# A change to a kernel

A Trainium2 kernel in Tile for eight cores. Each change is traced through the code before it is run; then its result is given, and at the end why.

## The inputs

From the reference program:

~~~python
D_MODEL = 1024
BATCH = 1
SEQ = 1024
DEPTH = 1
CHUNK = 64
EPS = 1e-6
SB_HEADS = 8
SB_HEAD_DIM = 64
SB_WIDTH = SB_HEADS * SB_HEAD_DIM
SB_BLOCK = 128
DN_HEADS = 4
DN_HEAD_DIM = 128
DN_WIDTH = DN_HEADS * DN_HEAD_DIM
CONV_WIDTH = 4
DN_CHUNK = CHUNK
ADA_SCALE = 0.3
IN_SIZES = [SB_WIDTH] * 4 + [DN_WIDTH] * 4 + [DN_HEADS] * 2 + [D_MODEL] * 2
IN_COLS = sum(IN_SIZES)
IN_SPLITS = [int(s) for s in np.cumsum(IN_SIZES)[:-1]]
kernel_name = "hybrid_stickbreak_gated_deltanet_block"
_drawn_inputs = setup_float32
def setup_float32(seed: int = 0) -> dict:
    key = jax.random.key(0)
    ks = jax.random.split(key, 16)
    f32 = jnp.float32
    D = D_MODEL
    nrm = lambda k, shape, s: jax.random.normal(k, shape, f32) * s
    dt = jnp.exp(jax.random.uniform(ks[10], (DEPTH, DN_HEADS), f32, math.log(1e-3), math.log(1e-1)))
    return {
        "x": nrm(ks[0], (BATCH, SEQ, D), 1.0),
        "c": nrm(ks[1], (BATCH, D), 1.0),
        "ada_w": nrm(ks[2], (DEPTH, D, 3 * D), ADA_SCALE * D ** -0.5),
        "ada_b": nrm(ks[3], (DEPTH, 3 * D), 0.02),
        "norm_g": 1.0 + nrm(ks[4], (DEPTH, D), 0.02),
        "w_in": nrm(ks[5], (DEPTH, D, IN_COLS), D ** -0.5),
        "sb_q_g": 1.0 + nrm(ks[6], (DEPTH, SB_HEAD_DIM), 0.02),
        "sb_k_g": 1.0 + nrm(ks[7], (DEPTH, SB_HEAD_DIM), 0.02),
        "conv_w": nrm(ks[8], (DEPTH, CONV_WIDTH, 3 * DN_WIDTH), CONV_WIDTH ** -0.5),
        "dn_a_log": jnp.log(jax.random.uniform(ks[9], (DEPTH, DN_HEADS), f32, 1.0, 16.0)),
        "dn_dt_bias": dt + jnp.log(-jnp.expm1(-dt)),
        "dn_norm_g": 1.0 + nrm(ks[11], (DEPTH, DN_HEAD_DIM), 0.02),
        "w_branch_sb": nrm(ks[12], (DEPTH, SB_WIDTH, D), SB_WIDTH ** -0.5),
        "w_branch_dn": nrm(ks[13], (DEPTH, DN_WIDTH, D), DN_WIDTH ** -0.5),
        "w_out": nrm(ks[14], (DEPTH, D, D), D ** -0.5),
    }
def setup_float32(seed=0):
    import zlib
    import numpy as np
    out = dict(_drawn_inputs(seed))
    spreads = {}
    factors = {'ada_b': 6.337,
     'norm_g': 8.0,
     'sb_q_g': 8.0,
     'sb_k_g': 8.0,
     'dn_a_log': 6.049,
     'dn_dt_bias': 2.745,
     'dn_norm_g': 8.0}
    for name, (base, spread) in spreads.items():
        noise = np.random.default_rng([zlib.crc32(name.encode()), seed]).standard_normal(out[name].shape)
        drawn = base * np.exp(spread * noise) if base else spread * noise
        out[name] = __import__('jax').numpy.asarray(drawn.astype(out[name].dtype))
    for name, factor in factors.items():
        out[name] = (out[name] * factor).astype(out[name].dtype)
    return out
def setup_inputs():
    return {k: jnp.asarray(v).astype(jnp.bfloat16) for k, v in setup_float32(0).items()}
~~~

## The kernel

This version passes the check below. Parts that the changes do not touch are left out, as marked.

~~~python
import numpy as np
import ml_dtypes
import concourse.bass as bass
from concourse import mybir
F32 = mybir.dt.float32
BF = mybir.dt.bfloat16
AF = mybir.ActivationFunctionType
OP = mybir.AluOpType
AX = mybir.AxisListType
GROUPS = [list(range(8))]
P = 128
def input_shard_spec():
    ax = ("core_a", "core_b", "hbm")
    return {"ada_w": (None, None, ax), "ada_b": (None, ax)}
def _consts():
    i = np.arange(P)
    ident = (i[:, None] == i[None, :]).astype(np.float32)
    masks = []
    for l in range(7):
        b = 1 << l
        same = (i[:, None] // (2 * b)) == (i[None, :] // (2 * b))
        low = ((i[:, None] // b) % 2 == 1) & ((i[None, :] // b) % 2 == 0)
# ... lines 23 to 27 left out
    selk = np.zeros((P, 64), np.float32)
    selk[0:64] = 1.0 / 64
    selq = np.zeros((P, 1), np.float32)
# ... lines 31 to 35 left out
def kernel(tc, ins, outs):
# ... lines 37 to 41 left out
    half = pid % 2
# ... lines 43 to 46 left out
    NB = cbf.shape[1]
    with tc.sbuf_pool(name="sb", bufs=1) as sb, tc.sbuf_pool(name="wk", bufs=2) as wk, \
            tc.psum_pool(name="ps", bufs=1) as psp:
        def psA(shape, dt=F32, name="ps"):
            return psp.tile(shape, dt, tag="bankA", bufs=4, name=name)
        def psZ(shape, dt=F32, name="ps"):
            return psp.tile(shape, dt, tag="bankZ", bufs=2, name=name)
        def psW(shape, dt=F32, name="ps"):
            return psp.tile(shape, dt, tag="bankW", bufs=1, name=name)
        def psC(shape, dt=F32, name="ps"):
            return psp.tile(shape, dt, tag="bankC", bufs=1, name=name)
        def T(shape, dt, name, tag=None):
            return sb.tile(shape, dt, name=name, tag=tag or name)
        ACT = mybir.EngineType.Activation
        SP = mybir.EngineType.SP
        PE = mybir.EngineType.PE
        DVE = mybir.EngineType.DVE
        def gather(dst, src, **pat):
            with tc.collective(replica_groups=GROUPS, shared_outs=[dst], sems=1) as cc:
                (recv,) = cc.sems
                inc = cc.remote_dma_broadcast_einops(dst, src, remote_sem=recv, **pat)
                cc.wait_inc(recv, inc, acquire=[dst])
        AGP = dict(repeat="R p f -> S p R f")
# ... lines 70 to 82 left out
        xt = [T([P, 1024], BF, f"xt{i}") for i in range(9)]
# ... lines 84 to 86 left out
        sm = T([15, P], BF, "sm")
# ... lines 88 to 98 left out
        wdn = T([P, 8, 3, P], BF, "wdn")
        cfs = T([P, 3 * P], F32, "cfs")
        wsb = T([P, 8, 4, 64], BF, "wsb")
# ... lines 102 to 118 left out
        ident = cb[:, 0:P]
        onesb = cb[:, P:2 * P]
        trilb = cb[:, 2 * P:3 * P]
        msk = [cb[:, (3 + l) * P:(4 + l) * P] for l in range(7)]
        sbmask = cb[:, 10 * P:10 * P + 1024]
        selk = cb[:, 18 * P:18 * P + 64]
        selq = cb[:, 18 * P + 64:18 * P + 65]
# ... lines 126 to 128 left out
        eps = T([P, 1], F32, "eps")
        nc.vector.memset(eps[:], 1e-6)
        mhalf = T([P, 8], F32, "mhalf")
# ... lines 132 to 137 left out
        ss = T([P, 10], F32, "ss")
        rs = T([P, 10], F32, "rs")
        nc.vector.memset(ss[:], 1.0)
        mod = T([P, 4, 8], F32, "mod")
        hm = T([P, 8, 516], BF, "hm")
        ho = T([P, 8, 512], BF, "ho")
        hw = T([P, 8, P], BF, "hw")
        def sqstat(eng, i):
            junk = wk.tile([P, 1024], BF, name="junk", tag="w", bufs=2)
            if eng == 0:
                nc.scalar.activation(junk[:], xt[i][:], AF.Square, accum_out=ss[:, i:i + 1])
            else:
                nc.vector.tensor_tensor_reduce(out=junk[:], in0=xt[i][:], in1=xt[i][:], scale=1.0, scalar=0.0,
                                               op0=OP.mult, op1=OP.add, accum_out=ss[:, i:i + 1])
        def rstd(lo, hi):
            nc.scalar.activation(rs[:, lo:hi], ss[:, lo:hi], AF.Ln, bias=eps[:], scale=1.0 / 1024)
            nc.scalar.activation(rs[:, lo:hi], rs[:, lo:hi], AF.Exp, scale=-0.5)
        def prange(m, pst, xs, dst, base, dve=1):
            tp = pst([P, 2, 512], BF, name="tp")
            for kk_ in range(2):
                k = 2 * m + kk_
                for q in range(4):
                    nc.tensor.transpose(tp[:, kk_, q * P:(q + 1) * P], xs[q][:, k * P:(k + 1) * P], ident)
            for kk_ in range(2):
                k = 2 * m + kk_
                if kk_ == 0:
                    nc.vector.tensor_scalar(out=dst[:, k, base:base + 512], in0=tp[:, kk_, :], scalar1=mod[:, 1, k:k + 1],
                                            scalar2=mod[:, 0, k:k + 1], op0=OP.mult, op1=OP.add)
                else:
                    nc.scalar.activation(dst[:, k, base:base + 512], tp[:, kk_, :], AF.Identity, scale=mod[:, 1, k:k + 1], bias=mod[:, 0, k:k + 1])
        xo = T([P, 1024], BF, "xo")
        xhh = T([3, 1024], BF, "xhh")
        gqk = T([64, 1], F32, "gqk")
        gb = T([P, 1024], F32, "gb")
        beta = T([P, 4], F32, "beta")
        av = T([P, 4], F32, "av")
        ea = T([P, 1], F32, "ea")
        t0 = T([P, 4], F32, "t0")
        t1 = T([P, 4], F32, "t1")
        t2 = T([P, 4], F32, "t2")
# ... lines 178 to 181 left out
        E = T([P, 4, P], BF, "E")
        Em = T([P, 4, P], BF, "Em")
        eg = T([P, 512], F32, "eg")
        ec = T([P, 3, 4], F32, "ec")
        pT = [T([P, 516], BF, f"pT{s}") for s in range(3)]
        cT = [T([P, 512], BF, f"cT{s}") for s in range(3)]
        qT, kT, vT = cT
# ... lines 189 to 191 left out
        rk = T([P, 4], F32, "rk")
        rq = T([P, 4], F32, "rq")
        rqh = T([P, 4], F32, "rqh")
        bb = T([P, 4], F32, "bb")
        br = T([P, 4], F32, "br")
        be = T([P, 4], F32, "be")
        kS = T([64, 1024], BF, "kS")
        qS = T([64, 1024], BF, "qS")
        zS = T([P, 8, 64], BF, "zS")
        rqs = T([P, 8], F32, "rqs")
        vzf = T([P, 8, P], BF, "vzf")
        def bc(a):
            return a.unsqueeze(2).broadcast_to([P, 4, P])
# ... lines 205 to 210 left out
        ce = T([P, 8], F32, "ce")
        nc.scalar.activation(ce[:], sm1T[:, 8:16], AF.Exp, scale=-1.0)
        nc.vector.tensor_scalar_add(ce[:], ce[:], 1.0)
        nc.vector.reciprocal(ce[:], ce[:])
        scb = T([P, 8], BF, "scb")
        nc.vector.tensor_mul(scb[:], ce[:], sm1T[:, 8:16])
        mp = psA([P, 3])
        for j in range(3):
            for k in range(8):
                nc.tensor.matmul(mp[:, j:j + 1], ada[:, k, j * P:(j + 1) * P], scb[:, k:k + 1], start=(k == 0), stop=(k == 7))
        mloc = T([P, 3], F32, "mloc")
        nc.vector.tensor_tensor(out=mloc[:], in0=mp[:], in1=sm1T[:, 16:19], op=OP.add)
        mall = T([P, 8, 3], F32, "mall")
        gather(mall[:], mloc[:], **AGP)
        mcol = mall[:].rearrange("p r f -> p (r f)")
        nc.vector.tensor_copy(wzb[0:1, 0, 0:1], mloc[0:1, 0:1])
        late_loads()
        warm = psA([P, 384], name="warm")
        for k in range(12):
            nc.tensor.matmul(warm[:], ident, ada[:, k % 8, :], start=True, stop=True)
        sqstat(0, 0)
        sqstat(1, 1)
        sqstat(0, 2)
        sqstat(1, 3)
        rstd(0, 4)
        for i in (0, 1, 3):
            nc.vector.tensor_scalar_mul(xt[i][:], xt[i][:], rs[:, i:i + 1])
        nc.gpsimd.tensor_scalar(out=xt[2][:], in0=xt[2][:], scalar1=rs[:, 2:3], scalar2=0.0, op0=OP.mult, op1=OP.add)
        junkh = wk.tile([3, 1024], BF, name="junkh", tag="w", bufs=2)
        nc.scalar.activation(junkh[:], xh[:], AF.Square, accum_out=ss[0:3, 9:10])
        rstd(9, 10)
        nc.vector.tensor_copy(mod[:, 0, :], mcol[:, 0:8])
        nc.vector.scalar_tensor_tensor(out=mod[:, 1, :], in0=mcol[:, 8:16], scalar=1.0, in1=ng, op0=OP.add, op1=OP.mult)
        for m in range(4):
            prange(m, psA, xt[0:4], hm, 4)
        nc.vector.tensor_scalar_mul(xhh[:], xh[:], rs[0:3, 9:10])
        nc.vector.tensor_scalar_mul(mod[:, 2:4, :], mod[:, 0:2, :], halfm[:])
        zbs = []
        for g in range(2):
            zb = psZ([P, 2, 136], name="zb")
            for c in range(2):
                cc_ = 2 * g + c
                for k in range(8):
                    nc.tensor.matmul(zb[:, c, :], hm[:, k, 4 + P * cc_:4 + P * (cc_ + 1)], wzb[:, k, :], start=(k == 0), stop=(k == 7))
            zbs.append(zb)
        tph = psW([P, 8, 4], BF)
        for k in range(8):
            nc.tensor.transpose(tph[:, k, 0:3], xhh[:, k * P:(k + 1) * P], ident[0:3, 0:3])
        smq = psC([P, 16], BF)
        nc.tensor.transpose(smq[:, 0:15], sm[:], ident[0:15, 0:15])
        smT = T([P, 15], F32, "smT")
        nc.vector.tensor_copy(smT[:], smq[:, 0:15])
        dg = T([P, 12, P], BF, "dg")
        for s in (1, 0, 2):
            for j in range(4):
                n = 3 * j + s
                nc.gpsimd.tensor_scalar(out=dg[:, n, :], in0=ident, scalar1=smT[:, n:n + 1], scalar2=0.0, op0=OP.mult, op1=OP.add)
        for g in range(2):
            nc.vector.tensor_copy(zf[:, 2 * g:2 * g + 2, :], zbs[g][:])
        ba = zf[:, :, 128:136]
        nc.vector.tensor_copy(beta[:], ba[:, :, bass.ds(head, 1)].rearrange("p c o -> p (c o)"))
        nc.vector.tensor_copy(av[:], ba[:, :, bass.ds(head + 4, 1)].rearrange("p c o -> p (c o)"))
        nc.gpsimd.tensor_copy(adf[:], adt[:])
        pps = {}
        def proj(s):
            pp = psA([P, 512])
            for k in range(8):
                nc.tensor.matmul(pp[:], wdn[:, k, s, :], hm[:, k, 4:516], start=(k == 0), stop=(k == 7))
            pps[s] = pp
        def pcopy(s):
            nc.vector.tensor_copy(pT[s][:, 4:516], pps[s][:])
        def conv(s):
            cp = psA([P, 512])
            for j in range(4):
                nc.tensor.matmul(cp[:], dg[:, 3 * j + s, :], pT[s][:, 1 + j:513 + j], start=(j == 0), stop=(j == 3))
            pps[s] = cp
        def act(s):
            sg = wk.tile([P, 512], F32, name="sgc", tag="t512", bufs=3)
            nc.scalar.activation(sg[:], pps[s][:], AF.Tanh, scale=0.5)
            nc.vector.scalar_tensor_tensor(out=cT[s][:], in0=sg[:], scalar=1.0, in1=pps[s][:], op0=OP.add, op1=OP.mult)
        proj(1)
        nc.scalar.activation(beta[:], beta[:], AF.Exp, scale=-1.0)
        nc.scalar.activation(ea[:], adf[:, 0:1], AF.Exp)
        nc.vector.tensor_scalar_add(av[:], av[:], adf[:, 1:2])
        nc.vector.tensor_scalar_mul(t0[:], av[:], -1.0)
        nc.vector.tensor_tensor(out=t0[:], in0=t0[:], in1=av[:], op=OP.min)
        nc.scalar.activation(t1[:], t0[:], AF.Exp)
        for k in range(8):
            nc.vector.tensor_scalar(out=hm[:, k, 1:4], in0=tph[:, k, 0:3], scalar1=mod[:, 3, k:k + 1],
                                    scalar2=mod[:, 2, k:k + 1], op0=OP.mult, op1=OP.add)
        nc.vector.tensor_scalar_add(t2[:], t1[:], 1.0)
        nc.scalar.activation(t3[:], t2[:], AF.Ln)
        nc.scalar.preload_act_table_set("exp_and_others")
        sqstat(0, 4)
        sqstat(0, 5)
        pcopy(1)
        halo = psC([P, 3, 4])
        for s in range(3):
            for k in range(8):
                nc.tensor.matmul(halo[:, s, 0:3], wdn[:, k, s, :], hm[:, k, 1:4], start=(k == 0), stop=(k == 7))
        proj(0)
        nc.vector.tensor_scalar_add(t0[:], t2[:], -1.0)
        nc.vector.tensor_sub(t0[:], t1[:], t0[:])
        nc.vector.reciprocal(t2[:], t2[:])
        nc.vector.tensor_mul(t0[:], t0[:], t2[:])
        for s in (1, 0, 2):
            nc.vector.tensor_copy(pT[s][:, 1:4], halo[:, s, 0:3])
        conv(1)
        nc.vector.tensor_add(t3[:], t3[:], t0[:])
        nc.vector.scalar_tensor_tensor(out=t3[:], in0=av[:], scalar=0.0, in1=t3[:], op0=OP.max, op1=OP.add)
        nc.vector.tensor_scalar(out=ld[:], in0=t3[:], scalar1=ea[:], scalar2=-1.0, op0=OP.mult, op1=OP.mult)
        for c in range(4):
            nc.vector.tensor_scalar_mul(trl[:, c, :], trif, ld[:, c:c + 1])
        trlf = trl[:].rearrange("p c i -> p (c i)")
        pcopy(0)
        proj(2)
        act(1)
        gp_ = psA([P, 4, P], name="gps")
        for c in range(4):
            nc.tensor.matmul(gp_[:, c, :], trl[:, c, :], strf, start=True, stop=True)
        sqk = wk.tile([P, 512], BF, name="sqk", tag="b512", bufs=3)
        nc.vector.tensor_tensor(out=sqk[:], in0=kT[:], in1=kT[:], op=OP.mult)
        nc.scalar.activation(E[:], gp_[:], AF.Exp)
        gcol = psC([P, 3, 4], name="gcol")
        for n, m_ in enumerate((trif, strf, onef)):
            nc.tensor.matmul(gcol[:, n, :], m_, ld[:], start=True, stop=True)
        nc.scalar.activation(ec[:], gcol[:], AF.Exp)
        sqstat(0, 6)
        kqn = psW([P, 2, 4], name="kqn")
        for c in range(4):
            nc.tensor.matmul(kqn[:, 0, c:c + 1], sqk[:, c * P:(c + 1) * P], onesb[:, 0:1], start=True, stop=True)
        conv(0)
        kk = psA([P, 4, P], name="kk")
        for c in range(4):
            nc.tensor.matmul(kk[:, c, :], kT[:, c * P:(c + 1) * P], kT[:, c * P:(c + 1) * P], start=True, stop=True)
        nc.vector.tensor_scalar_add(beta[:], beta[:], 1.0)
        nc.vector.reciprocal(beta[:], beta[:])
        nc.vector.tensor_scalar_add(rk[:], kqn[:, 0, :], 4e-6)
        nc.gpsimd.tensor_tensor(out=rk[:], in0=rk[:], in1=mhalf[:, 0:4], op=OP.pow)
        pcopy(2)
        act(0)
        conv(2)
        nc.vector.scalar_tensor_tensor(out=br[:], in0=beta[:], scalar=0.5, in1=rk[:], op0=OP.mult, op1=OP.mult)
        nc.vector.scalar_tensor_tensor(out=bb[:], in0=br[:], scalar=2.0, in1=rk[:], op0=OP.mult, op1=OP.mult)
        nc.vector.tensor_mul(be[:], ec[:, 0, :], bb[:])
        M = T([P, 4, P], BF, "M")
        for c in range(4):
            nc.vector.scalar_tensor_tensor(out=M[:, c, :], in0=kk[:, c, :], scalar=bb[:, c:c + 1], in1=E[:, c, :], op0=OP.mult, op1=OP.mult)
        nc.gpsimd.tensor_tensor(out=Em[:], in0=E[:], in1=trilb.unsqueeze(1).broadcast_to([P, 4, P]), op=OP.mult)
        B = [T([P, 4, P], BF, f"B{l}") for l in range(7)]
        for l in range(7):
            eng = nc.vector if l < 1 else nc.gpsimd
            eng.tensor_tensor(out=B[l][:], in0=M[:], in1=msk[l].unsqueeze(1).broadcast_to([P, 4, P]), op=OP.mult)
        sqstat(0, 7)
        act(2)
        sgz = wk.tile([P, 4, P], F32, name="sgz", tag="t512", bufs=3)
        nc.scalar.activation(sgz[:], zf[:, :, 0:128], AF.Tanh, scale=0.5)
        sqstat(0, 8)
        nc.scalar.preload_act_table_set("natural_log_exp_and_others")
        def p_xhat():
            nc.vector.tensor_scalar(out=rs[:, 4:9], in0=ss[:, 4:9], scalar1=1.0 / 1024, scalar2=1e-6, op0=OP.mult, op1=OP.add)
            nc.gpsimd.tensor_tensor(out=rs[:, 4:9], in0=rs[:, 4:9], in1=mhalf[:, 0:5], op=OP.pow)
            nc.gpsimd.tensor_scalar(out=xo[:], in0=xt[8][:], scalar1=rs[:, 8:9], scalar2=0.0, op0=OP.mult, op1=OP.add)
            nc.vector.tensor_mul(gqk[:], smT[0:64, 12:13], smT[0:64, 13:14])
        def p_xhat2(i):
            nc.vector.tensor_scalar_mul(xt[i][:], xt[i][:], rs[:, i:i + 1])
        sbs = {}
        def p_qk(src, base, ofs):
            qk = psZ([P, 512], name="qk")
            for k in range(8):
                nc.tensor.matmul(qk[:], wsb[:, k, 0:2, :].rearrange("p a c -> p (a c)"), src[:, k, base:base + 512], start=(k == 0), stop=(k == 7))
            sqs = wk.tile([P, 512], BF, name="sqs", tag="b512", bufs=3)
            nc.scalar.activation(sqs[:], qk[:], AF.Square)
            sbs["qk"], sbs["sqs"] = qk, sqs
        def p_norm(ofs):
            qk, sqs = sbs["qk"], sbs["sqs"]
            kns = psZ([64, 512], name="kns")
            nc.tensor.matmul(kns[:], selk, sqs[:], start=True, stop=True)
            qns = psW([P, 4], name="qns")
            for c in range(4):
                nc.tensor.matmul(qns[:, c:c + 1], sqs[:, c * P:(c + 1) * P], selq, start=True, stop=True)
            rks = wk.tile([64, 512], F32, name="rks", tag="t512", bufs=3)
            rqt = wk.tile([P, 4], F32, name="rqt")
            nc.scalar.copy(qS[:, bass.ds(ofs * 512, 512)], qk[64:128, :])
            nc.scalar.activation(rks[:], kns[:], AF.Ln, bias=eps[0:64])
            nc.scalar.activation(rqt[:], qns[:], AF.Ln, bias=eps[:])
            nc.scalar.activation(rks[:], rks[:], AF.Exp, scale=-0.5)
            nc.scalar.activation(rqt[:], rqt[:], AF.Exp, scale=-0.5)
            nc.vector.tensor_scalar_mul(rqs[:, bass.ds(ofs * 4, 4)], rqt[:], -0.125)
            nc.vector.scalar_tensor_tensor(out=kS[:, bass.ds(ofs * 512, 512)], in0=qk[0:64, :], scalar=gqk[:], in1=rks[:], op0=OP.mult, op1=OP.mult)
        def p_vz(src, base, ofs, c):
            if c == 0:
                sbs["vz"] = psC([P, 4, P], name="vz")
            vz = sbs["vz"]
            for k in range(8):
                nc.tensor.matmul(vz[:, c, :], src[:, k, base + P * c:base + P * (c + 1)], wsb[:, k, 2:4, :].rearrange("p a c -> p (a c)"), start=(k == 0), stop=(k == 7))
            if c == 3:
                nc.scalar.copy(vzf[:, bass.ds(ofs * 4, 4), :], vz[:])
        osb = T([P, 8, 64], BF, "osb")
        sgm = T([P, 16, P], BF, "sgm")
        st = {}
        def p_sig():
            nc.scalar.preload_act_table_set("sigmoid_and_others")
            sgs = wk.tile([P, 8, 64], F32, name="sgs", tag="t512", bufs=3)
            nc.scalar.activation(sgs[:], vzf[:, :, 64:128], AF.Sigmoid)
            nc.gpsimd.tensor_tensor(out=zS[:], in0=vzf[:, :, 64:128], in1=sgs[:], op=OP.mult)
        def p_z(j, a):
            n = P * (j + 1)
            if a == 0:
                st[j] = wk.tile([P, 1032], F32, name="kp", tag="kp", bufs=3)
                nc.gpsimd.memset(st[j][:, n:n + 1], 1.0)
            m = min(512, n - a)
            z = psZ([P, 512], name="z")
            nc.tensor.matmul(z[:, 0:m], qS[:, j * P:(j + 1) * P], kS[:, a:a + m], start=True, stop=True)
            nc.scalar.activation(st[j][:, a:a + m], z[:, 0:m], AF.Sigmoid, scale=rqs[:, j:j + 1])
        def p_scan(j, hi):
            n = P * (j + 1)
            lo = max(0, hi - 256)
            kp = st[j]
            nc.vector.tensor_tensor_scan(out=kp[:, lo:hi][:, ::-1], data0=kp[:, lo:hi][:, ::-1], data1=sbmask[:, 1024 - n + lo:1024 - n + hi][:, ::-1],
                                         initial=kp[:, hi:hi + 1], op0=OP.mult, op1=OP.max)
            if lo == 0:
                w = wk.tile([P, 1024], BF, name="w", tag="w")
                nc.gpsimd.tensor_tensor(out=w[:, 0:n], in0=kp[:, 1:n + 1], in1=kp[:, 0:n], op=OP.subtract)
                st[j, "w"] = w
        def p_wt(j):
            w = st[j, "w"]
            wtp = psW([P, 8, P], BF, name="wtp")
            for b in range(j + 1):
                nc.tensor.transpose(wtp[:, b, :], w[:, b * P:(b + 1) * P], ident)
            wT = wk.tile([P, 8, P], BF, name="wT")
            for a in range(0, j + 1, 4):
                e = min(a + 4, j + 1)
                nc.scalar.copy(wT[:, a:e, :], wtp[:, a:e, :])
            st[j, "wT"] = wT
        def p_ov(j):
            wT = st[j, "wT"]
            ov = psA([P, 64], name="ov")
            for b in range(j + 1):
                nc.tensor.matmul(ov[:], wT[:, b, :], vzf[:, b, 0:64], start=(b == 0), stop=(b == j))
            nc.vector.tensor_mul(osb[:, j, :], ov[:], zS[:, j, :])
        def p_hw(m):
            tp = psW([P, 2, P], BF, name="tpo")
            for q in range(2):
                nc.tensor.transpose(tp[:, q, :], xo[:, (2 * m + q) * P:(2 * m + q + 1) * P], ident)
            for q in range(2):
                k = 2 * m + q
                nc.scalar.activation(hw[:, k, :], tp[:, q, :], AF.Identity, scale=mod[:, 1, k:k + 1], bias=mod[:, 0, k:k + 1])
        def p_mg(g, c):
            if c == 0:
                sbs["mg"] = psC([P, 4, P], name="mg")
            mg = sbs["mg"]
            for k in range(8):
                nc.tensor.matmul(mg[:, c, :], wm[g][:, k, c * P:(c + 1) * P], hw[:, k, :], start=(k == 0), stop=(k == 7))
            if c == 3:
                nc.scalar.activation(sgm[:, 4 * g:4 * g + 4, :], mg[:], AF.Sigmoid)
        mine = (hm, 4, half)
        oth = (ho, 0, 1 - half)
        Q = [lambda: p_qk(*mine), p_xhat, lambda: p_vz(*mine, 0), lambda: p_norm(half)]
        Q += [lambda c=c: p_vz(*mine, c) for c in (1, 2, 3)]
        Q += [lambda i=i: p_xhat2(i) for i in range(4, 8)]
        Q += [lambda m=m: prange(m, psZ, xt[4:8], ho, 0) for m in range(4)]
        Q += [lambda: p_qk(*oth), lambda: p_vz(*oth, 0), lambda: p_norm(1 - half)]
        Q += [lambda c=c: p_vz(*oth, c) for c in (1, 2, 3)]
        Q += [p_sig]
        mgs = [(lambda g=g, c=c: p_mg(g, c)) for g in range(4) for c in range(4)]
        hws = [lambda m=m: p_hw(m) for m in range(4)]
        def fr(j):
            n = P * (j + 1)
            zs_ = [lambda a=a: p_z(j, a) for a in range(0, n, 512)][::-1]
            zs_ = [lambda a=a: p_z(j, a) for a in range(0, n, 512)]
            return zs_ + [lambda h=h: p_scan(j, h) for h in range(n, 0, -256)]
        order = [7, 6, 5, 4, 3, 2, 1, 0]
        sbq = []
        for n_, j in enumerate(order):
            sbq += fr(j)
            if n_ >= 1:
                sbq.append(lambda j=order[n_ - 1]: p_wt(j))
            if n_ >= 2:
                sbq.append(lambda j=order[n_ - 2]: p_ov(j))
        sbq += [lambda: p_wt(order[7]), lambda: p_ov(order[6]), lambda: p_ov(order[7])]
        fill = hws + mgs
        out_q = []
        nf = 0
        for n_, p_ in enumerate(sbq):
            out_q.append(p_)
            while nf < len(fill) and nf * len(sbq) < (n_ + 1) * len(fill):
# ... lines 498 to 500 left out
        Q += out_q
        def pump(n):
            for _ in range(n):
                if Q:
                    Q.pop(0)()
# ... lines 506 to 512 left out
        for g in range(2):
# ... lines 514 to 516 left out
            Um[g] = wk.tile(G2, BF, name="Um", tag=f"Um{g}")
            nc.vector.tensor_tensor(out=Um[g][:], in0=idb, in1=b0p[:], op=OP.subtract)
            Tm[g] = wk.tile(G2, BF, name="Tm", tag=f"Tm{g}")
            nc.vector.tensor_tensor(out=Tm[g][:], in0=idb, in1=B[0][:, 2 * g:2 * g + 2, :], op=OP.subtract)
        pump(1)
        def extra(l):
            if l == 1:
                ktp = psA([P, 4, P], BF, name="ktp")
                vtp = psA([P, 4, P], BF, name="vtp")
                for c in range(4):
                    nc.tensor.transpose(ktp[:, c, :], kT[:, c * P:(c + 1) * P], ident)
                nc.vector.tensor_tensor(out=kv[:, :, 0, :], in0=ktp[:], in1=bc(be[:]), op=OP.mult)
                nc.vector.tensor_tensor(out=Kt[:], in0=ktp[:], in1=bc(ec[:, 1, :]), op=OP.mult)
                for c in range(4):
                    nc.tensor.transpose(vtp[:, c, :], vT[:, c * P:(c + 1) * P], ident)
                nc.vector.tensor_tensor(out=kv[:, :, 1, :], in0=vtp[:], in1=bc(br[:]), op=OP.mult)
            if l == 2:
                kq = psA([P, 4, P], name="kq")
                for c in range(4):
                    nc.tensor.matmul(kq[:, c, :], kT[:, c * P:(c + 1) * P], qT[:, c * P:(c + 1) * P], start=True, stop=True)
                etp = psA([P, 4, P], BF, name="etp")
                for c in range(4):
                    nc.tensor.transpose(etp[:, c, :], Em[:, c, :], ident)
                ETs = wk.tile([P, 512], BF, name="ETs", tag="b512", bufs=3)
                nc.scalar.copy(ETs[:].rearrange("p (c i) -> p c i", i=P), etp[:])
                nc.vector.tensor_tensor(out=inT[:], in0=kq[:], in1=ETs[:].rearrange("p (c i) -> p c i", i=P), op=OP.mult)
            if l == 3:
                egp = psA([P, 512], name="egp")
                nc.tensor.matmul(egp[:], onef, trlf, start=True, stop=True)
                nc.scalar.activation(eg[:], egp[:], AF.Exp)
                nc.gpsimd.tensor_tensor(out=qe[:], in0=qT[:], in1=eg[:], op=OP.mult)
                sqq = wk.tile([P, 512], BF, name="sqq", tag="b512", bufs=3)
                nc.gpsimd.tensor_tensor(out=sqq[:], in0=qT[:], in1=qT[:], op=OP.mult)
                st["sqq"] = sqq
            if l == 5:
                qn_ = psA([P, 4], name="qn_")
                for c in range(4):
                    nc.tensor.matmul(qn_[:, c:c + 1], st["sqq"][:, c * P:(c + 1) * P], onesb[:, 0:1], start=True, stop=True)
                nc.vector.tensor_scalar_add(rq[:], qn_[:], 4e-6)
                nc.gpsimd.tensor_tensor(out=rq[:], in0=rq[:], in1=mhalf[:, 0:4], op=OP.pow)
                nc.vector.tensor_scalar_mul(rq[:], rq[:], float(128 ** -0.5))
                nc.vector.tensor_scalar_mul(rqh[:], rq[:], 0.5)
        Ys = [None, None]
        def inv_y(l, g):
            yp = psA(G2, name="yp")
            for c in range(2):
                nc.tensor.matmul(yp[:, c, :], B[l][:, 2 * g + c, :], Um[g][:, c, :], start=True, stop=True)
            Ys[g] = wk.tile(G2, BF, name="Y", tag=f"Y{g}")
            nc.scalar.mul(Ys[g][:], yp[:], -1.0)
        def inv_u(l, g):
            Y = Ys[g]
            up = psA(G2, name="up")
            for c in range(2):
                nc.tensor.matmul(up[:, c, :], Tm[g][:, c, :], Y[:, c, :], start=True, stop=True)
            Un = wk.tile(G2, BF, name="Um", tag=f"Um{g}")
            nc.vector.tensor_tensor(out=Un[:], in0=Um[g][:], in1=up[:], op=OP.add)
            Um[g] = Un
            if l < 6:
                tp_ = psA(G2, name="tp_")
                Tn = wk.tile(G2, BF, name="Tm", tag=f"Tm{g}")
                if g == 0:
                    for c in range(2):
                        nc.tensor.matmul(tp_[:, c, :], Y[:, c, :], Tm[g][:, c, :], start=True, stop=True)
                    nc.vector.tensor_tensor(out=Tn[:], in0=Tm[g][:], in1=tp_[:], op=OP.add)
                else:
                    for c in range(2):
                        nc.tensor.matmul(tp_[:, c, :], Y[:, c, :], Tm[g][:, c, :], start=True, stop=False)
                        nc.tensor.matmul(tp_[:, c, :], ident, Tm[g][:, c, :], start=False, stop=True)
                    nc.scalar.copy(Tn[:], tp_[:])
                Tm[g] = Tn
        for l in range(1, 7):
            for g in range(2):
                inv_y(l, g)
                if g == 1:
                    extra(l)
                else:
                    pump(2)
            for g in range(2):
                inv_u(l, g)
                pump(1 if g == 0 else 2)
        WU = T([P, 4, 2, P], BF, "WU", tag="xt2")
        Bc = T([P, 4, P], F32, "Bc")
        AT = T([P, 4, P], BF, "AT")
# ... lines 600 to 617 left out
        S = T([P, P], BF, "S1")
# ... lines 619 to 627 left out
        for c in range(1, 4):
            sp = psA([P, P], name="sp")
            nc.tensor.matmul(sp[:], AT[:, c, :], S[:], start=True, stop=True)
            S = T([P, P], BF, f"S{c + 1}")
# ... lines 632 to 646 left out
        D = [T([P, P], BF, f"D{c}") for c in range(4)]
# ... lines 648 to 650 left out
        def outc(c):
            nc.tensor.matmul(op_[:, c, :], inT[:, c, :], WU[:, c, 1, :], start=True, stop=False)
            nc.tensor.matmul(op_[:, c, :], Qh[:, c, :], D[c][:], start=False, stop=True)
            osq = wk.tile([P, P], F32, name="osq")
            nc.scalar.activation(osq[:], op_[:, c, :], AF.Square, accum_out=so[:, c:c + 1])
# ... lines 656 to 725 left out
        for n in range(4):
# ... lines 727 to 730 left out
            tmp = wk.tile([P, 256], F32, name="tmp", tag="t512", bufs=3)
# ... lines 732 to 738 left out
~~~

## The check

Each version is built for the chip and then run in the instruction-level simulator with its race detector on. The run must end, and the outputs must be finite and agree with the reference within bounds. A version can fail by a data race, a semaphore race, a deadlock, NaN or inf, wrong values, a read of memory that it has not written, or a refusal by the build. The simulator fills memory that was never written with NaN and refuses most reads of bytes that still belong to an earlier tile. Tile gives a tile its slot at its first write; tiles of one tag take their slots in the order in which the code first writes them, while other ready work may be reordered; a deadlock over slots is found when the kernel is built.

## Change 1, to the kernel above

~~~diff
--- before.py
+++ after.py
@@ -160,7 +160,7 @@
                     nc.tensor.transpose(tp[:, kk_, q * P:(q + 1) * P], xs[q][:, k * P:(k + 1) * P], ident)
             for kk_ in range(2):
                 k = 2 * m + kk_
-                if kk_ == 0:
+                if kk_ == 0 or m == 3:
                     nc.vector.tensor_scalar(out=dst[:, k, base:base + 512], in0=tp[:, kk_, :], scalar1=mod[:, 1, k:k + 1],
                                             scalar2=mod[:, 0, k:k + 1], op0=OP.mult, op1=OP.add)
                 else:
@@ -214,6 +214,7 @@
         nc.vector.reciprocal(ce[:], ce[:])
         scb = T([P, 8], BF, "scb")
         nc.vector.tensor_mul(scb[:], ce[:], sm1T[:, 8:16])
+        sqstat(1, 1)
         mp = psA([P, 3])
         for j in range(3):
             for k in range(8):
@@ -228,10 +229,18 @@
         warm = psA([P, 384], name="warm")
         for k in range(12):
             nc.tensor.matmul(warm[:], ident, ada[:, k % 8, :], start=True, stop=True)
+        smq = psC([P, 16], BF)
+        nc.tensor.transpose(smq[:, 0:15], sm[:], ident[0:15, 0:15])
+        smT = T([P, 15], F32, "smT")
+        nc.vector.tensor_copy(smT[:], smq[:, 0:15])
+        dg = T([P, 12, P], BF, "dg")
+        for s in (1, 0, 2):
+            for j in range(4):
+                n = 3 * j + s
+                nc.gpsimd.tensor_scalar(out=dg[:, n, :], in0=ident, scalar1=smT[:, n:n + 1], scalar2=0.0, op0=OP.mult, op1=OP.add)
         sqstat(0, 0)
-        sqstat(1, 1)
         sqstat(0, 2)
-        sqstat(1, 3)
+        sqstat(0, 3)
         rstd(0, 4)
         for i in (0, 1, 3):
             nc.vector.tensor_scalar_mul(xt[i][:], xt[i][:], rs[:, i:i + 1])
@@ -245,6 +254,12 @@
             prange(m, psA, xt[0:4], hm, 4)
         nc.vector.tensor_scalar_mul(xhh[:], xh[:], rs[0:3, 9:10])
         nc.vector.tensor_scalar_mul(mod[:, 2:4, :], mod[:, 0:2, :], halfm[:])
+        tph = psW([P, 8, 4], BF)
+        for k in range(8):
+            nc.tensor.transpose(tph[:, k, 0:3], xhh[:, k * P:(k + 1) * P], ident[0:3, 0:3])
+        for k in range(8):
+            nc.vector.tensor_scalar(out=hm[:, k, 1:4], in0=tph[:, k, 0:3], scalar1=mod[:, 3, k:k + 1],
+                                    scalar2=mod[:, 2, k:k + 1], op0=OP.mult, op1=OP.add)
         zbs = []
         for g in range(2):
             zb = psZ([P, 2, 136], name="zb")
@@ -253,18 +268,6 @@
                 for k in range(8):
                     nc.tensor.matmul(zb[:, c, :], hm[:, k, 4 + P * cc_:4 + P * (cc_ + 1)], wzb[:, k, :], start=(k == 0), stop=(k == 7))
             zbs.append(zb)
-        tph = psW([P, 8, 4], BF)
-        for k in range(8):
-            nc.tensor.transpose(tph[:, k, 0:3], xhh[:, k * P:(k + 1) * P], ident[0:3, 0:3])
-        smq = psC([P, 16], BF)
-        nc.tensor.transpose(smq[:, 0:15], sm[:], ident[0:15, 0:15])
-        smT = T([P, 15], F32, "smT")
-        nc.vector.tensor_copy(smT[:], smq[:, 0:15])
-        dg = T([P, 12, P], BF, "dg")
-        for s in (1, 0, 2):
-            for j in range(4):
-                n = 3 * j + s
-                nc.gpsimd.tensor_scalar(out=dg[:, n, :], in0=ident, scalar1=smT[:, n:n + 1], scalar2=0.0, op0=OP.mult, op1=OP.add)
         for g in range(2):
             nc.vector.tensor_copy(zf[:, 2 * g:2 * g + 2, :], zbs[g][:])
         ba = zf[:, :, 128:136]
@@ -288,6 +291,17 @@
             sg = wk.tile([P, 512], F32, name="sgc", tag="t512", bufs=3)
             nc.scalar.activation(sg[:], pps[s][:], AF.Tanh, scale=0.5)
             nc.vector.scalar_tensor_tensor(out=cT[s][:], in0=sg[:], scalar=1.0, in1=pps[s][:], op0=OP.add, op1=OP.mult)
+        def rest_stats(lo, hi):
+            n = hi - lo
+            nc.vector.tensor_scalar(out=rs[:, lo:hi], in0=ss[:, lo:hi], scalar1=1.0 / 1024, scalar2=1e-6, op0=OP.mult, op1=OP.add)
+            nc.gpsimd.tensor_tensor(out=rs[:, lo:hi], in0=rs[:, lo:hi], in1=mhalf[:, 0:n], op=OP.pow)
+        halo = psC([P, 3, 4])
+        def halo_mm(s):
+            for k in range(8):
+                nc.tensor.matmul(halo[:, s, 0:3], wdn[:, k, s, :], hm[:, k, 1:4], start=(k == 0), stop=(k == 7))
+        sqstat(0, 4)
+        sqstat(0, 5)
+        halo_mm(1)
         proj(1)
         nc.scalar.activation(beta[:], beta[:], AF.Exp, scale=-1.0)
         nc.scalar.activation(ea[:], adf[:, 0:1], AF.Exp)
@@ -295,117 +309,135 @@
         nc.vector.tensor_scalar_mul(t0[:], av[:], -1.0)
         nc.vector.tensor_tensor(out=t0[:], in0=t0[:], in1=av[:], op=OP.min)
         nc.scalar.activation(t1[:], t0[:], AF.Exp)
-        for k in range(8):
-            nc.vector.tensor_scalar(out=hm[:, k, 1:4], in0=tph[:, k, 0:3], scalar1=mod[:, 3, k:k + 1],
-                                    scalar2=mod[:, 2, k:k + 1], op0=OP.mult, op1=OP.add)
         nc.vector.tensor_scalar_add(t2[:], t1[:], 1.0)
         nc.scalar.activation(t3[:], t2[:], AF.Ln)
         nc.scalar.preload_act_table_set("exp_and_others")
-        sqstat(0, 4)
-        sqstat(0, 5)
+        nc.vector.tensor_scalar_add(t0[:], t2[:], -1.0)
+        nc.vector.tensor_copy(pT[1][:, 1:4], halo[:, 1, 0:3])
         pcopy(1)
-        halo = psC([P, 3, 4])
-        for s in range(3):
-            for k in range(8):
-                nc.tensor.matmul(halo[:, s, 0:3], wdn[:, k, s, :], hm[:, k, 1:4], start=(k == 0), stop=(k == 7))
+        halo_mm(0)
+        halo_mm(2)
         proj(0)
-        nc.vector.tensor_scalar_add(t0[:], t2[:], -1.0)
+        sqstat(0, 6)
         nc.vector.tensor_sub(t0[:], t1[:], t0[:])
         nc.vector.reciprocal(t2[:], t2[:])
         nc.vector.tensor_mul(t0[:], t0[:], t2[:])
-        for s in (1, 0, 2):
-            nc.vector.tensor_copy(pT[s][:, 1:4], halo[:, s, 0:3])
-        conv(1)
         nc.vector.tensor_add(t3[:], t3[:], t0[:])
         nc.vector.scalar_tensor_tensor(out=t3[:], in0=av[:], scalar=0.0, in1=t3[:], op0=OP.max, op1=OP.add)
         nc.vector.tensor_scalar(out=ld[:], in0=t3[:], scalar1=ea[:], scalar2=-1.0, op0=OP.mult, op1=OP.mult)
         for c in range(4):
             nc.vector.tensor_scalar_mul(trl[:, c, :], trif, ld[:, c:c + 1])
         trlf = trl[:].rearrange("p c i -> p (c i)")
+        conv(1)
+        for s in (0, 2):
+            nc.vector.tensor_copy(pT[s][:, 1:4], halo[:, s, 0:3])
         pcopy(0)
-        proj(2)
-        act(1)
+        nc.vector.tensor_scalar_add(beta[:], beta[:], 1.0)
+        nc.vector.reciprocal(beta[:], beta[:])
         gp_ = psA([P, 4, P], name="gps")
         for c in range(4):
             nc.tensor.matmul(gp_[:, c, :], trl[:, c, :], strf, start=True, stop=True)
+        act(1)
         sqk = wk.tile([P, 512], BF, name="sqk", tag="b512", bufs=3)
         nc.vector.tensor_tensor(out=sqk[:], in0=kT[:], in1=kT[:], op=OP.mult)
         nc.scalar.activation(E[:], gp_[:], AF.Exp)
+        proj(2)
+        kqn = psW([P, 2, 4], name="kqn")
+        for c in range(4):
+            nc.tensor.matmul(kqn[:, 0, c:c + 1], sqk[:, c * P:(c + 1) * P], onesb[:, 0:1], start=True, stop=True)
+        kk = psA([P, 4, P], name="kk")
+        for c in range(4):
+            nc.tensor.matmul(kk[:, c, :], kT[:, c * P:(c + 1) * P], kT[:, c * P:(c + 1) * P], start=True, stop=True)
+        nc.vector.tensor_scalar_add(rk[:], kqn[:, 0, :], 4e-6)
+        nc.gpsimd.tensor_tensor(out=rk[:], in0=rk[:], in1=mhalf[:, 0:4], op=OP.pow)
+        pcopy(2)
+        conv(0)
         gcol = psC([P, 3, 4], name="gcol")
         for n, m_ in enumerate((trif, strf, onef)):
             nc.tensor.matmul(gcol[:, n, :], m_, ld[:], start=True, stop=True)
+        sqstat(0, 7)
+        act(0)
         nc.scalar.activation(ec[:], gcol[:], AF.Exp)
-        sqstat(0, 6)
-        kqn = psW([P, 2, 4], name="kqn")
-        for c in range(4):
-            nc.tensor.matmul(kqn[:, 0, c:c + 1], sqk[:, c * P:(c + 1) * P], onesb[:, 0:1], start=True, stop=True)
-        conv(0)
-        kk = psA([P, 4, P], name="kk")
-        for c in range(4):
-            nc.tensor.matmul(kk[:, c, :], kT[:, c * P:(c + 1) * P], kT[:, c * P:(c + 1) * P], start=True, stop=True)
-        nc.vector.tensor_scalar_add(beta[:], beta[:], 1.0)
-        nc.vector.reciprocal(beta[:], beta[:])
-        nc.vector.tensor_scalar_add(rk[:], kqn[:, 0, :], 4e-6)
-        nc.gpsimd.tensor_tensor(out=rk[:], in0=rk[:], in1=mhalf[:, 0:4], op=OP.pow)
-        pcopy(2)
-        act(0)
-        conv(2)
         nc.vector.scalar_tensor_tensor(out=br[:], in0=beta[:], scalar=0.5, in1=rk[:], op0=OP.mult, op1=OP.mult)
         nc.vector.scalar_tensor_tensor(out=bb[:], in0=br[:], scalar=2.0, in1=rk[:], op0=OP.mult, op1=OP.mult)
-        nc.vector.tensor_mul(be[:], ec[:, 0, :], bb[:])
         M = T([P, 4, P], BF, "M")
         for c in range(4):
             nc.vector.scalar_tensor_tensor(out=M[:, c, :], in0=kk[:, c, :], scalar=bb[:, c:c + 1], in1=E[:, c, :], op0=OP.mult, op1=OP.mult)
-        nc.gpsimd.tensor_tensor(out=Em[:], in0=E[:], in1=trilb.unsqueeze(1).broadcast_to([P, 4, P]), op=OP.mult)
         B = [T([P, 4, P], BF, f"B{l}") for l in range(7)]
         for l in range(7):
             eng = nc.vector if l < 1 else nc.gpsimd
             eng.tensor_tensor(out=B[l][:], in0=M[:], in1=msk[l].unsqueeze(1).broadcast_to([P, 4, P]), op=OP.mult)
-        sqstat(0, 7)
+            if l == 2:
+                rest_stats(4, 8)
+        nc.gpsimd.tensor_tensor(out=Em[:], in0=E[:], in1=trilb.unsqueeze(1).broadcast_to([P, 4, P]), op=OP.mult)
+        conv(2)
+        nc.vector.tensor_mul(be[:], ec[:, 0, :], bb[:])
         act(2)
         sgz = wk.tile([P, 4, P], F32, name="sgz", tag="t512", bufs=3)
         nc.scalar.activation(sgz[:], zf[:, :, 0:128], AF.Tanh, scale=0.5)
-        sqstat(0, 8)
         nc.scalar.preload_act_table_set("natural_log_exp_and_others")
-        def p_xhat():
-            nc.vector.tensor_scalar(out=rs[:, 4:9], in0=ss[:, 4:9], scalar1=1.0 / 1024, scalar2=1e-6, op0=OP.mult, op1=OP.add)
-            nc.gpsimd.tensor_tensor(out=rs[:, 4:9], in0=rs[:, 4:9], in1=mhalf[:, 0:5], op=OP.pow)
+        def p_xhat2(i):
+            nc.vector.tensor_scalar_mul(xt[i][:], xt[i][:], rs[:, i:i + 1])
+        def p_own():
+            sqstat(0, 8)
+            rest_stats(8, 9)
             nc.gpsimd.tensor_scalar(out=xo[:], in0=xt[8][:], scalar1=rs[:, 8:9], scalar2=0.0, op0=OP.mult, op1=OP.add)
             nc.vector.tensor_mul(gqk[:], smT[0:64, 12:13], smT[0:64, 13:14])
-        def p_xhat2(i):
-            nc.vector.tensor_scalar_mul(xt[i][:], xt[i][:], rs[:, i:i + 1])
         sbs = {}
-        def p_qk(src, base, ofs):
-            qk = psZ([P, 512], name="qk")
-            for k in range(8):
-                nc.tensor.matmul(qk[:], wsb[:, k, 0:2, :].rearrange("p a c -> p (a c)"), src[:, k, base:base + 512], start=(k == 0), stop=(k == 7))
-            sqs = wk.tile([P, 512], BF, name="sqs", tag="b512", bufs=3)
-            nc.scalar.activation(sqs[:], qk[:], AF.Square)
-            sbs["qk"], sbs["sqs"] = qk, sqs
-        def p_norm(ofs):
-            qk, sqs = sbs["qk"], sbs["sqs"]
-            kns = psZ([64, 512], name="kns")
-            nc.tensor.matmul(kns[:], selk, sqs[:], start=True, stop=True)
-            qns = psW([P, 4], name="qns")
-            for c in range(4):
-                nc.tensor.matmul(qns[:, c:c + 1], sqs[:, c * P:(c + 1) * P], selq, start=True, stop=True)
-            rks = wk.tile([64, 512], F32, name="rks", tag="t512", bufs=3)
-            rqt = wk.tile([P, 4], F32, name="rqt")
-            nc.scalar.copy(qS[:, bass.ds(ofs * 512, 512)], qk[64:128, :])
-            nc.scalar.activation(rks[:], kns[:], AF.Ln, bias=eps[0:64])
-            nc.scalar.activation(rqt[:], qns[:], AF.Ln, bias=eps[:])
-            nc.scalar.activation(rks[:], rks[:], AF.Exp, scale=-0.5)
-            nc.scalar.activation(rqt[:], rqt[:], AF.Exp, scale=-0.5)
-            nc.vector.tensor_scalar_mul(rqs[:, bass.ds(ofs * 4, 4)], rqt[:], -0.125)
-            nc.vector.scalar_tensor_tensor(out=kS[:, bass.ds(ofs * 512, 512)], in0=qk[0:64, :], scalar=gqk[:], in1=rks[:], op0=OP.mult, op1=OP.mult)
-        def p_vz(src, base, ofs, c):
-            if c == 0:
-                sbs["vz"] = psC([P, 4, P], name="vz")
-            vz = sbs["vz"]
-            for k in range(8):
-                nc.tensor.matmul(vz[:, c, :], src[:, k, base + P * c:base + P * (c + 1)], wsb[:, k, 2:4, :].rearrange("p a c -> p (a c)"), start=(k == 0), stop=(k == 7))
-            if c == 3:
-                nc.scalar.copy(vzf[:, bass.ds(ofs * 4, 4), :], vz[:])
+        def proj_pieces(src, base, ofs):
+            v = {}
+            def qk(k0):
+                if k0 == 0:
+                    v["qk"] = psZ([P, 512], name="qk")
+                for k in range(k0, k0 + 2):
+                    nc.tensor.matmul(v["qk"][:], wsb[:, k, 0:2, :].rearrange("p a c -> p (a c)"), src[:, k, base:base + 512], start=(k == 0), stop=(k == 7))
+            def sq():
+                v["sqs"] = wk.tile([P, 512], BF, name="sqs", tag="b512", bufs=3)
+                nc.scalar.activation(v["sqs"][:], v["qk"][:], AF.Square)
+            def kn():
+                v["kns"] = psZ([64, 512], name="kns")
+                nc.tensor.matmul(v["kns"][:], selk, v["sqs"][:], start=True, stop=True)
+                v["qns"] = psW([P, 4], name="qns")
+                for c in range(4):
+                    nc.tensor.matmul(v["qns"][:, c:c + 1], v["sqs"][:, c * P:(c + 1) * P], selq, start=True, stop=True)
+            def qcopy():
+                nc.scalar.copy(qS[:, bass.ds(ofs * 512, 512)], v["qk"][64:128, :])
+            def lns():
+                v["rks"] = wk.tile([64, 512], F32, name="rks", tag="t512", bufs=3)
+                v["rqt"] = wk.tile([P, 4], F32, name="rqt")
+                nc.scalar.activation(v["rks"][:], v["kns"][:], AF.Ln, bias=eps[0:64])
+                nc.scalar.activation(v["rqt"][:], v["qns"][:], AF.Ln, bias=eps[:])
+            def exps():
+                nc.scalar.activation(v["rks"][:], v["rks"][:], AF.Exp, scale=-0.5)
+                nc.scalar.activation(v["rqt"][:], v["rqt"][:], AF.Exp, scale=-0.5)
+            def kfin():
+                nc.vector.tensor_scalar_mul(rqs[:, bass.ds(ofs * 4, 4)], v["rqt"][:], -0.125)
+                nc.vector.scalar_tensor_tensor(out=kS[:, bass.ds(ofs * 512, 512)], in0=v["qk"][0:64, :], scalar=gqk[:], in1=v["rks"][:], op0=OP.mult, op1=OP.mult)
+            def vz(c):
+                if c == 0:
+                    v["vz"] = psC([P, 4, P], name="vz")
+                for k in range(8):
+                    nc.tensor.matmul(v["vz"][:, c, :], src[:, k, base + P * c:base + P * (c + 1)], wsb[:, k, 2:4, :].rearrange("p a c -> p (a c)"), start=(k == 0), stop=(k == 7))
+            def vcopy():
+                nc.scalar.copy(vzf[:, bass.ds(ofs * 4, 4), :], v["vz"][:])
+            return [lambda: qk(0), lambda: qk(2), lambda: qk(4), lambda: qk(6), lambda: vz(0), sq, lambda: vz(1), kn, qcopy, lambda: vz(2), lns,
+                    lambda: vz(3), exps, vcopy, kfin]
+        def tp_pieces(m):
+            v = {}
+            def tr(q0):
+                if q0 == 0:
+                    v["tp"] = psZ([P, 2, 512], BF, name="tp")
+                k = 2 * m + q0
+                for q in range(4):
+                    nc.tensor.transpose(v["tp"][:, q0, q * P:(q + 1) * P], xt[4 + q][:, k * P:(k + 1) * P], ident)
+            def ev(q0):
+                k = 2 * m + q0
+                if q0 == 0:
+                    nc.vector.tensor_scalar(out=ho[:, k, :], in0=v["tp"][:, q0, :], scalar1=mod[:, 1, k:k + 1],
+                                            scalar2=mod[:, 0, k:k + 1], op0=OP.mult, op1=OP.add)
+                else:
+                    nc.scalar.activation(ho[:, k, :], v["tp"][:, q0, :], AF.Identity, scale=mod[:, 1, k:k + 1], bias=mod[:, 0, k:k + 1])
+            return [lambda: tr(0), lambda: tr(1)], [lambda: ev(0), lambda: ev(1)]
         osb = T([P, 8, 64], BF, "osb")
         sgm = T([P, 16, P], BF, "sgm")
         st = {}
@@ -416,12 +448,16 @@
             nc.gpsimd.tensor_tensor(out=zS[:], in0=vzf[:, :, 64:128], in1=sgs[:], op=OP.mult)
         def p_z(j, a):
             n = P * (j + 1)
+            m = min(512, n - a)
             if a == 0:
                 st[j] = wk.tile([P, 1032], F32, name="kp", tag="kp", bufs=3)
                 nc.gpsimd.memset(st[j][:, n:n + 1], 1.0)
-            m = min(512, n - a)
             z = psZ([P, 512], name="z")
+            st[j, a] = z
             nc.tensor.matmul(z[:, 0:m], qS[:, j * P:(j + 1) * P], kS[:, a:a + m], start=True, stop=True)
+        def p_sg(j, a):
+            m = min(512, P * (j + 1) - a)
+            z = st[j, a]
             nc.scalar.activation(st[j][:, a:a + m], z[:, 0:m], AF.Sigmoid, scale=rqs[:, j:j + 1])
         def p_scan(j, hi):
             n = P * (j + 1)
@@ -438,17 +474,19 @@
             wtp = psW([P, 8, P], BF, name="wtp")
             for b in range(j + 1):
                 nc.tensor.transpose(wtp[:, b, :], w[:, b * P:(b + 1) * P], ident)
-            wT = wk.tile([P, 8, P], BF, name="wT")
-            for a in range(0, j + 1, 4):
-                e = min(a + 4, j + 1)
-                nc.scalar.copy(wT[:, a:e, :], wtp[:, a:e, :])
-            st[j, "wT"] = wT
+            st[j, "wT"] = wk.tile([P, 8, P], BF, name="wT")
+            st[j, "wtp"] = wtp
+        def p_wc(j, a):
+            e = min(a + 4, j + 1)
+            nc.scalar.copy(st[j, "wT"][:, a:e, :], st[j, "wtp"][:, a:e, :])
         def p_ov(j):
             wT = st[j, "wT"]
             ov = psA([P, 64], name="ov")
             for b in range(j + 1):
                 nc.tensor.matmul(ov[:], wT[:, b, :], vzf[:, b, 0:64], start=(b == 0), stop=(b == j))
-            nc.vector.tensor_mul(osb[:, j, :], ov[:], zS[:, j, :])
+            st[j, "ov"] = ov
+        def p_os(j):
+            nc.vector.tensor_mul(osb[:, j, :], st[j, "ov"][:], zS[:, j, :])
         def p_hw(m):
             tp = psW([P, 2, P], BF, name="tpo")
             for q in range(2):
@@ -464,31 +502,34 @@
                 nc.tensor.matmul(mg[:, c, :], wm[g][:, k, c * P:(c + 1) * P], hw[:, k, :], start=(k == 0), stop=(k == 7))
             if c == 3:
                 nc.scalar.activation(sgm[:, 4 * g:4 * g + 4, :], mg[:], AF.Sigmoid)
-        mine = (hm, 4, half)
-        oth = (ho, 0, 1 - half)
-        Q = [lambda: p_qk(*mine), p_xhat, lambda: p_vz(*mine, 0), lambda: p_norm(half)]
-        Q += [lambda c=c: p_vz(*mine, c) for c in (1, 2, 3)]
-        Q += [lambda i=i: p_xhat2(i) for i in range(4, 8)]
-        Q += [lambda m=m: prange(m, psZ, xt[4:8], ho, 0) for m in range(4)]
-        Q += [lambda: p_qk(*oth), lambda: p_vz(*oth, 0), lambda: p_norm(1 - half)]
-        Q += [lambda c=c: p_vz(*oth, c) for c in (1, 2, 3)]
+        Q = proj_pieces(hm, 4, half)
+        Q[5:5] = [p_own] + [lambda i=i: p_xhat2(i) for i in range(4, 8)]
+        tps = [tp_pieces(m) for m in range(4)]
+        for m in range(4):
+            Q += tps[m][0]
+            Q += tps[m][1]
+        Q += proj_pieces(ho, 0, 1 - half)
         Q += [p_sig]
+        NPROJ = len(Q)
         mgs = [(lambda g=g, c=c: p_mg(g, c)) for g in range(4) for c in range(4)]
         hws = [lambda m=m: p_hw(m) for m in range(4)]
-        def fr(j):
-            n = P * (j + 1)
-            zs_ = [lambda a=a: p_z(j, a) for a in range(0, n, 512)][::-1]
-            zs_ = [lambda a=a: p_z(j, a) for a in range(0, n, 512)]
-            return zs_ + [lambda h=h: p_scan(j, h) for h in range(n, 0, -256)]
         order = [7, 6, 5, 4, 3, 2, 1, 0]
         sbq = []
         for n_, j in enumerate(order):
-            sbq += fr(j)
-            if n_ >= 1:
-                sbq.append(lambda j=order[n_ - 1]: p_wt(j))
+            n = P * (j + 1)
+            sbq += [lambda j=j, a=a: p_z(j, a) for a in range(0, n, 512)]
             if n_ >= 2:
                 sbq.append(lambda j=order[n_ - 2]: p_ov(j))
-        sbq += [lambda: p_wt(order[7]), lambda: p_ov(order[6]), lambda: p_ov(order[7])]
+            sbq += [lambda j=j, a=a: p_sg(j, a) for a in range(0, n, 512)]
+            if n_ >= 1:
+                jj = order[n_ - 1]
+                sbq.append(lambda j=jj: p_wt(j))
+            sbq += [lambda j=j, h=h: p_scan(j, h) for h in range(n, 0, -256)]
+            if n_ >= 1:
+                sbq += [lambda j=jj, a=a: p_wc(j, a) for a in range(0, jj + 1, 4)]
+            if n_ >= 2:
+                sbq.append(lambda j=order[n_ - 2]: p_os(j))
+        sbq += [lambda: p_ov(order[6]), lambda: p_wt(order[7]), lambda: p_os(order[6]), lambda: p_wc(order[7], 0), lambda: p_ov(order[7]), lambda: p_os(order[7])]
         fill = hws + mgs
         out_q = []
         nf = 0
@@ -518,7 +559,6 @@
             nc.vector.tensor_tensor(out=Um[g][:], in0=idb, in1=b0p[:], op=OP.subtract)
             Tm[g] = wk.tile(G2, BF, name="Tm", tag=f"Tm{g}")
             nc.vector.tensor_tensor(out=Tm[g][:], in0=idb, in1=B[0][:, 2 * g:2 * g + 2, :], op=OP.subtract)
-        pump(1)
         def extra(l):
             if l == 1:
                 ktp = psA([P, 4, P], BF, name="ktp")
@@ -589,11 +629,10 @@
                 inv_y(l, g)
                 if g == 1:
                     extra(l)
-                else:
-                    pump(2)
+                pump(2)
             for g in range(2):
                 inv_u(l, g)
-                pump(1 if g == 0 else 2)
+                pump(2)
         WU = T([P, 4, 2, P], BF, "WU", tag="xt2")
         Bc = T([P, 4, P], F32, "Bc")
         AT = T([P, 4, P], BF, "AT")
~~~

### Trace

1. Hunks in order.
 - prange: `if kk_ == 0 or m == 3` moves the last eviction from ScalarE to VectorE.
 - `sqstat(1, 1)` moves above `mp`; it reads xt[1], writes a junk tile (tag "w") and ss column 1.
 - smq (bankC), smT and dg move up behind `warm`; `sqstat(0, 3)` replaces `sqstat(1, 3)`.
 - tph (bankW) and the hm columns 1..3 move up before zb.
 - `rest_stats`, `halo_mm` and an early halo tile (bankC) appear; sqstat 4 to 7 move.
 - The DeltaNet front is reordered: bankA, bankC, bankW.
 - p_qk, p_norm and p_vz become `proj_pieces`; prange for ho becomes `tp_pieces`.
 - p_z splits into p_z/p_sg, p_wt into p_wt/p_wc, p_ov into p_ov/p_os.
 - The Q order is rebuilt; `pump(1)` goes and the loop pumps become 2 each.

2. prange with m = 3: k = 6 and k = 7 both use `nc.vector.tensor_scalar` with a PSUM input, two pointer scalars of the one F32 tile mod, and an SBUF output. That is legal, and computes the scale-and-bias that Identity gave.

3. Does the early `sqstat(1, 1)` meet its data? ss is filled by `nc.vector.memset(ss[:], 1.0)` earlier, and its column is then overwritten by accum_out. xt[1] must be loaded by then. Its load is in left-out lines, either beside the declaration or in late_loads, which is now called after this read. The printed lines do not decide it. `rstd(0, 4)` still follows all four statistics, with columns 0, 2 and 3 from ScalarE.

4. The moved smq block stands after late_loads(), as it did before. smq is copied to smT at once, so bankC's only slot is free for halo. dg is built on GpSimd from SBUF operands only, and conv reads it later.

5. tph: xhh and mod[:, 2:4, :] are written in the two lines above it. The eight tensor_scalar calls then write hm[:, k, 1:4] for k = 0..7, before `halo_mm(1)` reads them. bankW passes tph → kqn, and tph's last reader precedes kqn's first write.

6. halo is one bank with three groups of eight matmuls: s = 1, then 0, then 2. The Trainium skill's PSUM page says that a start clears bits over the whole bank, not the data. Group 1 has finished by then, so clearing harms nothing. `nc.vector.tensor_copy(pT[1][:, 1:4], halo[:, 1, 0:3])` stands between the PE groups; Tile orders two engines on one bank of a tile, so no collision arises. gcol, the next bankC tile, is first written after the copies for s = 0 and 2.

7. Are conv inputs complete? conv(1) reads pT[1] columns 1..515: 1..3 from halo, 4..515 from pcopy(1), both earlier. conv(0) follows pcopy(0) and its halo copy, and conv(2) follows pcopy(2). The dictionary pps is shared: pcopy(0) runs before conv(0) overwrites pps[0]; act(1) follows conv(1); pcopy(2) follows proj(2) and precedes conv(2). Names resolve properly.

8. bankA, four slots, order of first writes: pp1, pp0, cp1, gps, pp2, kk, cp0, cp2. pp2 needs pp1 (read by pcopy(1)); kk needs one more, pp0 (pcopy(0)); cp0 needs cp1 (act(1)); cp2 needs gps (the Exp into E). Each reader stands earlier in the code, so no cycle.

9. Scalars. beta gets Exp, +1 and reciprocal before br. rk is formed from kqn before br and bb. `be` moves behind B, and is first read in extra(1). ec is written after gcol and read by `be`. Em is written before extra(2) transposes it.

10. rest_stats(4, 8) runs at l == 2 of the B loop; sqstat 4, 5, 6, 7 all stand earlier, and mhalf[:, 0:4] matches width 4. rest_stats(8, 9) follows sqstat(0, 8) inside p_own, with width 1. p_xhat2(4..7) reads rs columns 4..7 only. gqk is written in p_own at Q index 5, well before kfin.

11. proj_pieces: qk goes in k0 = 0, 2, 4, 6, so k runs 0..7 with start at 0 and stop at 7. The four vz calls precede vcopy. bankZ's two slots hold qk and kns; kns's last reader is lns, qk's is kfin, and both precede tp's first write. bankC: own vz is read by vcopy before the other half's vz. Each call has its own v, so closures do not mix halves. tp_pieces fills both [512] halves of one 2 KiB bank, and ev writes ho[:, k, :] with k = 2m + q0 over all eight.

12. Attention queue. For n_ = 0: z(7,0), z(7,512), sg, sg, then scans at 1024, 768, 512, 256. Both bankZ slots are taken by the two z tiles, and both sg reads precede z(6,0). For j = 3 there is one z. p_scan's initial column n is the memset 1.0; later ones are the previous scan's column.

13. Does a fill piece fall between p_wt and p_wc? Piece counts are 8, 11, 12, 12, 9, 8, 7, 7 and 6, in all 80, with 20 fills, so by the printed while condition fills come after indices 0, 4, 8, 12. Index 12 is p_wt(7), so p_hw(3) follows it, and p_wc(7, ·) stands at 17 and 18. Both wtp and tpo use bankW, which has one slot. tpo's first transpose must therefore wait for copies written later in the code.

14. Is that a cycle? p_wc(7, a) needs only wtp's transposes and a wT slot (two buffers, the first user). It does not need tpo, p_hw's activations or the scans. Tile fixes the order of first writes within the tag, wtp7, tpo3, wtp6, and may take other ready work ahead, so the ScalarE copies go before p_hw(3)'s blocked activations. The wait closes.

15. The same test for ov: it holds a bankA slot from p_ov to p_os, while later bankA tiles ask for slots. It cannot wait on a later bankA tile. mg pieces span pops, but only their own matmuls and one sigmoid are needed.

16. wT, two slots: wT5's first copy needs wT7 released by p_ov(7), earlier in code. w, two slots: w5 needs p_wt(7), earlier. kp, three slots: kp4 needs the kp7 subtraction, earlier. p_ov(order[6]) follows p_wc(order[6], ·) from n_ = 7; the last head goes wt, wc, ov, os.

17. The inversion loop now pumps 8 per level, 48 pops, against 52 projection pieces. The remainder must be drained by left-out lines. b512 order is sqk, ETs or sqs, sqq, sqs; sqq's reader in extra(5) needs no later b512 tile.

18. Weighing: no certain fault was found. The riskiest new access is p_hw(3)'s write of the single bankW slot between p_wt(7) and p_wc(7); it is closed by `nc.scalar.copy(st[j, "wT"][:, a:e, :], st[j, "wtp"][:, a:e, :])`, which depends on nothing behind the blocked transpose. The remaining doubt is xt[1]'s unseen load. The forecast is a pass.

Verdict before the run: it passes the check (chance of passing: 77 in 100).

### Result

The version deadlocked.

~~~text
concourse.bass_interp.DeadlockException: Deadlock detected!
Tile wo0_1489 (needed by I-1491, InstDMACopy from kernel.py::728) is waiting for a slot of tag 'wm0' of pool 'sb' (bufs=1); all of that tag's slots are held by wm0_149.
Tile wo1_1490 (needed by I-1492, InstDMACopy from kernel.py::728) is waiting for a slot of tag 'wm1' of pool 'sb' (bufs=1); all of that tag's slots are held by wm1_150.
Tile tpo_1151 (needed by I-1152, InstMatmult from kernel.py::493) is waiting for a slot of tag 'bankW' of pool 'ps' (bufs=1); all of that tag's slots are held by wtp_1141.
Tile kp_1343 (needed by I-1344, InstMemset from kernel.py::454) is waiting for a slot of tag 'kp' (without tag= or offset=, a tile's tag is its name) of pool 'wk' (bufs=3); all of that tag's slots are held by kp_1183, kp_1242, kp_1299.
If the tiles on a line above must be live at the same time, raise bufs= for their tag or give some of them another tag.
Core 0, ins I-1153, InstMatmult from kernel.py::493 deadlocked waiting for instruction I-1152, InstMatmult from kernel.py::493 to start in instruction I-1153
Core 0, ins I-1154, InstActivation from kernel.py::496 deadlocked waiting for instruction I-1153, InstMatmult from kernel.py::493 to complete in instruction I-1154
Core 0, ins I-1154, InstActivation from kernel.py::496 deadlocked waiting for instruction I-1152, InstMatmult from kernel.py::493 to complete in instruction I-1154
Core 0, ins I-1155, InstActivation from kernel.py::496 deadlocked waiting for instruction I-1154, InstActivation from kernel.py::496 to start in instruction I-1155
Core 0, ins I-1173, InstMatmult from kernel.py::502 deadlocked waiting for instruction I-1153, InstMatmult from kernel.py::493 to start in instruction I-1173
Core 0, ins I-1174, InstMatmult from kernel.py::502 deadlocked waiting for instruction I-1173, InstMatmult from kernel.py::502 to start in instruction I-1174
[cut]
~~~

## Trying a fix

Steps 13 and 14 saw the wait but wrongly opened it. `wtp_1141` is p_wt(7), queue index 12; the fill behind that index is p_hw(3), whose tile `tpo_1151` asks for bankW's only slot. Its matmuls I-1152 and I-1153 stall, so activation I-1154 stalls, and I-1155 waits for I-1154 to start: ScalarE keeps its order. The p_wc(7) copies at indices 17 and 18, which would free wtp, stand behind them. The kp, wm0 and wm1 lines follow from the stalled engines; the list is cut. The change's early `sbq.append(lambda j=jj: p_wt(j))`, with its copies split off, sets it off. A repair must keep p_hw outside that span. Moving p_wt behind the scans does so and keeps all piece counts.

~~~diff
--- before.py
+++ after.py
@@ -524,7 +524,7 @@
             if n_ >= 1:
                 jj = order[n_ - 1]
-                sbq.append(lambda j=jj: p_wt(j))
             sbq += [lambda j=j, h=h: p_scan(j, h) for h in range(n, 0, -256)]
             if n_ >= 1:
+                sbq.append(lambda j=jj: p_wt(j))
                 sbq += [lambda j=jj, a=a: p_wc(j, a) for a in range(0, jj + 1, 4)]
             if n_ >= 2:
~~~

The scans of head 6 now take indices 12 to 15, p_hw(3) follows index 12, and p_wt(7) stands at 16 with its copies at 17 and 18. Only an mg piece, which uses bankC, can fall between. Two w tiles are live at once, within the tag's two slots, as before the change. Piece counts and pump boundaries stay. The left-out lines could still hide a second slot fault, now or in bankA while ov is held. Chance of passing: 85 in 100.

The patched version passed the check.

The run confirms that the slot cycle is gone; the patched version was not run on a chip. "Steps 13 and 14 saw the wait but wrongly opened it" blames one step too many: step 13 is right, and only step 14 settled the wait wrongly. The list of waits is cut before the `p_wc` copies, so their place in the cycle is read from the code. The patch cures the fault and keeps the split pieces. It gives up only the transposes' place ahead of the scans in code order. "A repair must keep p_hw outside that span" is too strong: another tag for tpo, with a slot free there, would also do. Joining `p_wc` to `p_wt` is another place to mend.

## Why change 1 failed

Where an engine keeps its code order, a slot wait can end only if, for at least one of the tag's held slots, the remaining readers on that engine can run without passing an instruction that is blocked by that wait; here the tag has one slot, and the message shows ScalarE and TensorE keeping their order. Before the change `p_wt` emitted transposes and copies in one queue piece, so no fill could fall between them.

On a chip. The build stops while the instructions are being ordered, so no program exists and nothing reaches a chip.

The trace in hindsight. Step 14 went wrong. Step 13 had the exact pair and the right indices. Step 14 then closed it with "so the ScalarE copies go before p_hw(3)'s blocked activations". That took the licence to reorder ready work as a promise that an engine passes over an earlier blocked instruction of its own. Nothing was cited for that.

The code showed the danger: `nc.scalar.activation(hw[:, k, :], tp[:, q, :], AF.Identity, ...)` and the copy in `p_wc` are both `nc.scalar`, the activation is written first, and `psW` has `bufs=1`.

Step 15 argues the same way for `p_os`, from its data alone and without its place on VectorE; the split of ov is not the fault, since the patched version keeps it. Step 18 repeats the error by naming that copy as the closing line. The doubt about xt[1] in step 3 is not a fault either: the patched version keeps the early `sqstat(1, 1)` and passes.

To carry over. When a change splits a tile's write from its read in a work queue with interleaved filler, find any filler that first writes a tile of the same tag in the gap while all of the tag's slots are held. If an instruction that waits for that write, directly or through another engine, stands ahead of the read on the reader's engine, treat that engine as keeping code order.
